# Start-up loads of the hybrid pool / RG-LRU / conformer step: a packed first transfer, finer first splits, an earlier norm close and coarser output pieces

A Trainium2 kernel in Tile, reviewed for correctness before it was run.

## The reference

~~~python
import jax, jax.numpy as jnp
from jax import lax
import numpy as np
D_MODEL = 2048
BATCH = 1
SEQ = 256
DEPTH = 1
DEC_BATCH = 8
DEC_SEQ = 1
PAST_LEN = 2048
PAGE_SIZE = 128
POOL_WIDTH = D_MODEL // 4
POOL_WINDOWS = (2, 4, 8, 16)
POOL_GROUPS = len(POOL_WINDOWS)
POOL_GROUP_DIM = POOL_WIDTH // POOL_GROUPS
POOL_BUF = max(POOL_WINDOWS) - 1
LRU_WIDTH = D_MODEL // 2
LRU_BLOCKS = 8
LRU_BLOCK_DIM = LRU_WIDTH // LRU_BLOCKS
LRU_CONV = 4
LRU_C = 8.0
CONF_WIDTH = D_MODEL // 4
CONF_CONV = 31
D_FF = 4 * D_MODEL
N_BRANCH = 3
IN_COLS = POOL_WIDTH + 2 * LRU_WIDTH + 2 * CONF_WIDTH
EPS = 1e-6
kernel_name = "hybrid_pool_rglru_conformer_step"
def rms_norm(x, g):
    xf = x.astype(jnp.float32)
    y = xf * lax.rsqrt(jnp.mean(xf * xf, axis=-1, keepdims=True) + EPS)
    return (y * g.astype(jnp.float32)).astype(x.dtype)
def layer_norm(x, g, b):
    xf = x.astype(jnp.float32)
    mu = jnp.mean(xf, axis=-1, keepdims=True)
    var = jnp.mean(jnp.square(xf - mu), axis=-1, keepdims=True)
    y = (xf - mu) * lax.rsqrt(var + EPS)
    return (y * g.astype(jnp.float32) + b.astype(jnp.float32)).astype(x.dtype)
def causal_dwconv(buf, x, w, b):
    ext = jnp.concatenate([buf.astype(x.dtype), x], axis=1)
    out = lax.conv_general_dilated(
        ext, w[:, None, :].astype(x.dtype), window_strides=(1,), padding='VALID',
        dimension_numbers=('NWC', 'WIO', 'NWC'), feature_group_count=x.shape[-1])
    k1 = w.shape[0] - 1
    return out + b.astype(x.dtype), ext[:, ext.shape[1] - k1:]
def pool_mixer(u, buf, start_pos, w_grp, scale):
    B, T, P = u.shape
    ext = jnp.concatenate([buf.astype(u.dtype), u], axis=1)
    cs = jnp.cumsum(ext.astype(jnp.float32), axis=1)
    cs = jnp.concatenate([jnp.zeros((B, 1, P), jnp.float32), cs], axis=1)
    end = cs[:, POOL_BUF + 1:POOL_BUF + 1 + T]
    pos = (start_pos + jnp.arange(T)).astype(jnp.float32)
    pooled = []
    for gi, w in enumerate(POOL_WINDOWS):
        sl = slice(gi * POOL_GROUP_DIM, (gi + 1) * POOL_GROUP_DIM)
        s = end[:, :, sl] - cs[:, POOL_BUF + 1 - w:POOL_BUF + 1 - w + T, sl]
        cnt = jnp.minimum(jnp.float32(w), pos + 1.0)
        pooled.append(s / cnt[None, :, None])
    d = jnp.concatenate(pooled, axis=-1) - u.astype(jnp.float32)
    d = d.astype(u.dtype).reshape(B, T, POOL_GROUPS, POOL_GROUP_DIM)
    y = jnp.einsum('btgc,gcd->btgd', d, w_grp).reshape(B, T, P) * scale
    return y, ext[:, ext.shape[1] - POOL_BUF:]
def rg_lru(x, h0, start_pos, w_a, b_a, w_x, b_x, lam):
    B, T, R = x.shape
    xb = x.reshape(B, T, LRU_BLOCKS, LRU_BLOCK_DIM)
    gate_r = jax.nn.sigmoid((jnp.einsum('btnc,ncd->btnd', xb, w_a).reshape(B, T, R) + b_a).astype(jnp.float32))
    gate_i = jax.nn.sigmoid((jnp.einsum('btnc,ncd->btnd', xb, w_x).reshape(B, T, R) + b_x).astype(jnp.float32))
    log_a = -LRU_C * gate_r * jax.nn.softplus(-lam.astype(jnp.float32))
    reset = ((start_pos + jnp.arange(T)) == 0)[None, :, None]
    a = jnp.where(reset, 0.0, jnp.exp(log_a))
    mult = jnp.where(reset, 1.0, jnp.sqrt(-jnp.expm1(2.0 * log_a)))
    bterm = x.astype(jnp.float32) * gate_i * mult
    bterm = bterm.at[:, 0].add(a[:, 0] * h0.astype(jnp.float32))
    def combine(l, r):
        return (l[0] * r[0], r[0] * l[1] + r[1])
    _, h = lax.associative_scan(combine, (a, bterm), axis=1)
    return h, h[:, -1]
def hybrid_layer(x, pool_buf, lru_buf, lru_h, conf_buf, start_pos, W):
    (g_mix, w_in, w_pool_grp, pool_scale, w_pool_br, w_lru_conv, b_lru_conv,
     w_lru_a, b_lru_a, w_lru_x, b_lru_x, lru_lambda, w_lru_br, w_conf_conv,
     b_conf_conv, g_conf, b_conf, w_conf_br, w_gate, b_gate, w_out, g_mlp,
     w_up, w_down) = W
    xn = rms_norm(x, g_mix)
    z = xn @ w_in
    c0 = POOL_WIDTH
    c1 = c0 + LRU_WIDTH
    c2 = c1 + LRU_WIDTH
    c3 = c2 + CONF_WIDTH
    u_pool, u_lru, u_gel, c_a, c_b = z[..., :c0], z[..., c0:c1], z[..., c1:c2], z[..., c2:c3], z[..., c3:]
    y_pool, new_pool = pool_mixer(u_pool, pool_buf, start_pos, w_pool_grp, pool_scale)
    y_pool = y_pool @ w_pool_br
    xc, new_lru_buf = causal_dwconv(lru_buf, u_lru, w_lru_conv, b_lru_conv)
    h, h_last = rg_lru(xc, lru_h, start_pos, w_lru_a, b_lru_a, w_lru_x, b_lru_x, lru_lambda)
    y_lru = (h.astype(x.dtype) * jax.nn.gelu(u_gel, approximate=True)) @ w_lru_br
    v = c_a * jax.nn.sigmoid(c_b)
    vc, new_conf = causal_dwconv(conf_buf, v, w_conf_conv, b_conf_conv)
    y_conf = jax.nn.silu(layer_norm(vc, g_conf, b_conf)) @ w_conf_br
    gates = jax.nn.sigmoid(xn @ w_gate + b_gate)
    g_a, g_b, g_c = jnp.split(gates, N_BRANCH, axis=-1)
    x = x + (g_a * y_pool + g_b * y_lru + g_c * y_conf) @ w_out
    hid = jnp.square(jax.nn.relu(rms_norm(x, g_mlp) @ w_up))
    x = x + hid @ w_down
    return x, new_pool, new_lru_buf, h_last.astype(x.dtype), new_conf
def setup_inputs(seed: int = 0) -> dict:
    key = jax.random.key(seed)
    ks = jax.random.split(key, 40)
    f32 = jnp.float32
    def nrm(k, shape, scale):
        return jax.random.normal(k, shape, f32) * scale
    D, L = D_MODEL, DEPTH
    p = 1.0 / (1.0 + 0.0)
    a0 = jax.random.uniform(ks[0], (L, LRU_WIDTH), f32, 0.9, 0.999)
    s = a0 ** (1.0 / LRU_C)
    lru_lambda = jnp.log(s) - jnp.log1p(-s)
    return {
        "x_prompt": nrm(ks[1], (BATCH, SEQ, D), 1.0),
        "x_sample": nrm(ks[2], (DEC_BATCH, DEC_SEQ, D), 1.0),
        "state_pool": nrm(ks[3], (L, DEC_BATCH, POOL_BUF, POOL_WIDTH), 1.0),
        "state_lru_conv": nrm(ks[4], (L, DEC_BATCH, LRU_CONV - 1, LRU_WIDTH), 1.0),
        "state_lru_h": nrm(ks[5], (L, DEC_BATCH, LRU_WIDTH), 0.5),
        "state_conf_conv": nrm(ks[6], (L, DEC_BATCH, CONF_CONV - 1, CONF_WIDTH), 1.0),
        "g_mix": 1.0 + nrm(ks[7], (L, D), 0.05),
        "w_in": nrm(ks[8], (L, D, IN_COLS), D ** -0.5),
        "w_pool_grp": nrm(ks[9], (L, POOL_GROUPS, POOL_GROUP_DIM, POOL_GROUP_DIM), POOL_GROUP_DIM ** -0.5),
        "pool_scale": 1.0 + nrm(ks[10], (L, POOL_WIDTH), 0.1),
        "w_pool_br": nrm(ks[11], (L, POOL_WIDTH, D), POOL_WIDTH ** -0.5),
        "w_lru_conv": nrm(ks[12], (L, LRU_CONV, LRU_WIDTH), LRU_CONV ** -0.5),
        "b_lru_conv": nrm(ks[13], (L, LRU_WIDTH), 0.02),
        "w_lru_a": nrm(ks[14], (L, LRU_BLOCKS, LRU_BLOCK_DIM, LRU_BLOCK_DIM), LRU_BLOCK_DIM ** -0.5),
        "b_lru_a": nrm(ks[15], (L, LRU_WIDTH), 0.02),
        "w_lru_x": nrm(ks[16], (L, LRU_BLOCKS, LRU_BLOCK_DIM, LRU_BLOCK_DIM), LRU_BLOCK_DIM ** -0.5),
        "b_lru_x": nrm(ks[17], (L, LRU_WIDTH), 0.02),
        "lru_lambda": lru_lambda,
        "w_lru_br": nrm(ks[18], (L, LRU_WIDTH, D), LRU_WIDTH ** -0.5),
        "w_conf_conv": nrm(ks[19], (L, CONF_CONV, CONF_WIDTH), CONF_CONV ** -0.5),
        "b_conf_conv": nrm(ks[20], (L, CONF_WIDTH), 0.02),
        "g_conf": 1.0 + nrm(ks[21], (L, CONF_WIDTH), 0.05),
        "b_conf": nrm(ks[22], (L, CONF_WIDTH), 0.02),
        "w_conf_br": nrm(ks[23], (L, CONF_WIDTH, D), CONF_WIDTH ** -0.5),
        "w_gate": nrm(ks[24], (L, D, N_BRANCH * D), D ** -0.5),
        "b_gate": nrm(ks[25], (L, N_BRANCH * D), 0.02),
        "w_out": nrm(ks[26], (L, D, D), D ** -0.5),
        "g_mlp": 1.0 + nrm(ks[27], (L, D), 0.05),
        "w_up": nrm(ks[28], (L, D, D_FF), D ** -0.5),
        "w_down": nrm(ks[29], (L, D_FF, D), 0.5 * D_FF ** -0.5),
        "g_final": 1.0 + nrm(ks[30], (D,), 0.05),
    }
def reference(x_prompt, x_sample, state_pool, state_lru_conv, state_lru_h, state_conf_conv,
              g_mix, w_in, w_pool_grp, pool_scale, w_pool_br, w_lru_conv, b_lru_conv,
              w_lru_a, b_lru_a, w_lru_x, b_lru_x, lru_lambda, w_lru_br, w_conf_conv,
              b_conf_conv, g_conf, b_conf, w_conf_br, w_gate, b_gate, w_out, g_mlp,
              w_up, w_down, g_final):
    Bp = x_prompt.shape[0]
    dt = x_prompt.dtype
    xp, xs = x_prompt, x_sample
    pool_p, lconv_p, lh_p, cconv_p = [], [], [], []
    pool_s, lconv_s, lh_s, cconv_s = [], [], [], []
    for l in range(DEPTH):
        W = (g_mix[l], w_in[l], w_pool_grp[l], pool_scale[l], w_pool_br[l], w_lru_conv[l],
             b_lru_conv[l], w_lru_a[l], b_lru_a[l], w_lru_x[l], b_lru_x[l], lru_lambda[l],
             w_lru_br[l], w_conf_conv[l], b_conf_conv[l], g_conf[l], b_conf[l], w_conf_br[l],
             w_gate[l], b_gate[l], w_out[l], g_mlp[l], w_up[l], w_down[l])
        xp, a1, a2, a3, a4 = hybrid_layer(
            xp,
            jnp.zeros((Bp, POOL_BUF, POOL_WIDTH), dt),
            jnp.zeros((Bp, LRU_CONV - 1, LRU_WIDTH), dt),
            jnp.zeros((Bp, LRU_WIDTH), dt),
            jnp.zeros((Bp, CONF_CONV - 1, CONF_WIDTH), dt),
            0, W)
        pool_p.append(a1); lconv_p.append(a2); lh_p.append(a3); cconv_p.append(a4)
        xs, b1, b2, b3, b4 = hybrid_layer(
            xs, state_pool[l], state_lru_conv[l], state_lru_h[l], state_conf_conv[l],
            PAST_LEN, W)
        pool_s.append(b1); lconv_s.append(b2); lh_s.append(b3); cconv_s.append(b4)
    y_prompt = rms_norm(xp, g_final)
    y_sample = rms_norm(xs, g_final)
    return (y_prompt, y_sample,
            jnp.stack(pool_p), jnp.stack(lconv_p), jnp.stack(lh_p), jnp.stack(cconv_p),
            jnp.stack(pool_s), jnp.stack(lconv_s), jnp.stack(lh_s), jnp.stack(cconv_s))
_drawn_inputs = setup_inputs
def setup_inputs(seed=0):
    import zlib
    import numpy as np
    out = dict(_drawn_inputs(seed))
    spreads = {}
    factors = {'b_lru_a': 8.0,
     'b_lru_x': 7.645,
     'b_conf_conv': 4.512,
     'g_conf': 3.502,
     'b_conf': 8.0,
     'b_gate': 8.0,
     'g_mlp': 2.914}
    for name, (base, spread) in spreads.items():
        noise = np.random.default_rng([zlib.crc32(name.encode()), seed]).standard_normal(out[name].shape)
        drawn = base * np.exp(spread * noise) if base else spread * noise
        out[name] = __import__('jax').numpy.asarray(drawn.astype(out[name].dtype))
    for name, factor in factors.items():
        out[name] = (out[name] * factor).astype(out[name].dtype)
    return out
~~~

## The kernel before

This version passed the check below.

Parts that the change does not touch are left out, as marked.

~~~python
from contextlib import ExitStack
import numpy as np
import concourse.bass as bass
import concourse.tile as tile
from concourse import mybir
from concourse._compat import with_exitstack
F32 = mybir.dt.float32
F32R = mybir.dt.float32r
AF = mybir.ActivationFunctionType
ALU = mybir.AluOpType
AX = mybir.AxisListType
P = 128
D = 2048
TP = 256
TS = 8
N = TP + TS
KD = D // P
EPS = 1e-6
LN_EXP = "natural_log_exp_and_others"
ROOT = "abs_reciprocal_sqrt_and_small"
GELU_C = 1.5957691216057308
GELU_K = 0.044715
_PARAMS = [("pool_scale", 4), ("w_lru_conv", 32), ("b_lru_conv", 8), ("b_lru_a", 8),
           ("b_lru_x", 8), ("lru_lambda", 8), ("w_conf_conv", 124), ("b_conf_conv", 4), ("g_conf", 4),
           ("b_conf", 4), ("b_gate", 48), ("g_mlp", 16), ("g_final", 16), ("count", 16)]
PCOL, _at = {}, 0
for _n, _c in _PARAMS:
    PCOL[_n] = (_at, _at + _c)
    _at += _c
NPAR = _at
S_POOL, S_LC, S_CC, S_H = 0, 512, 768, 1760
S_IN = 1824
O_POOL, O_LC, O_CC, O_H = 1824, 1884, 1908, 2028
S_OUT = 2036
CH = 1024
NRAW = 6
NHI = 4
LRU_AT = ((4, 1), (4, 3), (4, 5), (4, 6))
WARM = 8
DUAL = 4
AHEAD = 3
X_AT = {0: (4,), 1: (5,), 2: (6, 7), 3: (8, 9), 4: (10, 11), 5: (12, 13), 6: (14, 15)}
def weight_plan():
    groups = [("w_in", 0, 16, m) for m in (1, 2, 0, 3, 4, 6, 5)]
    for g in range(4):
        groups += [("w_gate", 0, 16, t) for t in ((0, 4, 1), (5,), (2, 6), (3, 7))[g]]
        groups += [("w_pool_br", 0, 4, g), ("w_lru_br", 0, 8, g)]
    for g in range(4):
        groups += [("w_gate", 0, 16, 8 + g)]
        groups += [("w_conf_br", 0, 4, m) for m in ((), (), (0, 1), (2, 3))[g]]
    groups += [("w_out", 0, 16, m) for m in range(4)]
    for q in range(4):
        groups += [("w_up", 0, 16, q * 4 + m) for m in range(4)]
        groups += [("w_down", q * 16, 16, m) for m in range(4)]
    chunks = [("dual", 0, k, CH) for k in range(DUAL)]
    for gi, (name, _, k, m) in enumerate(groups):
        for c in range(DUAL // 2 if gi < 2 else 0, k // 2):
            chunks.append(("dense", gi, c, CH))
            if name == "w_in" and (m, c) in LRU_AT:
                chunks.append(("lru", LRU_AT.index((m, c)), 0, 512))
            if (name, m) == ("w_gate", 0) and c == 3:
                chunks += [("grp", 0, 0, 512), ("none", 0, 0, 0)]
    return groups, chunks
@with_exitstack
def hybrid_step(ctx: ExitStack, tc: tile.TileContext, x_in, par_in, st_in, wall, y_out, st_out):
    nc = tc.nc
    cpool = ctx.enter_context(tc.tile_pool(name="cpool", bufs=1))
    psum = ctx.enter_context(tc.tile_pool(name="psum", bufs=8, space=bass.MemoryType.PSUM))
    ctx.enter_context(tc.manual_schedule())
    def f(ap):
        return ap.bitcast(F32)
    raw = cpool.tile([P, NRAW, CH], F32, name="raw")
    whi = cpool.tile([P, NHI, CH], F32R, name="whi")
    wlo = cpool.tile([P, NHI, CH], F32R, name="wlo")
    qtmp = cpool.tile([P, 16 * N], F32, name="qtmp", tag="Q")
    GX = cpool.tile([P, KD + KD * N], F32, name="GX")
    X = GX[:, KD:].rearrange("p (k n) -> p k n", k=KD)
    A = cpool.tile([P, 32, N], F32R, name="A")
    B = [cpool.tile([P, 8, N], F32, name=f"tmp{i}", tag=f"B{i}") for i in range(4)]
    sums = cpool.tile([P, 16, N], F32R, name="sums", tag="L")
    G = cpool.tile([P, 24, N], F32, name="G")
    par = cpool.tile([P, NPAR], F32, name="par")
    st = cpool.tile([P, S_OUT], F32, name="st")
    rstd = cpool.tile([P, N], F32, name="rstd")
    ones = cpool.tile([P, P], F32, name="ones")
    ones_r = cpool.tile([P, P], F32R, name="ones_r")
    eps = cpool.tile([P, 1], F32, name="eps")
    sp = cpool.tile([P, 16], F32, name="sp")
    gfin = cpool.tile([P, KD], F32, name="gfin")
    def pv(name, i=None, n=1):
        a, b = PCOL[name]
        return par[:, a:b] if i is None else par[:, a + i:a + i + n]
    def acc():
        return psum.tile([P, 512], F32, name="acc", tag="acc")
# ... lines 95 to 97 left out
    done = set()
    groups, chunks = weight_plan()
    n_pairs = len(chunks) // 2
    def dma_pair(p):
        s = (2 * p) % NRAW
        if p >= n_pairs:
            return
        if chunks[2 * p][3] == chunks[2 * p + 1][3] == CH:
            nc.sync.dma_start(raw[:, s:s + 2, :], wall[p].rearrange("p (a c) -> p a c", a=2))
        else:
            for h in range(2):
                if chunks[2 * p + h][3]:
                    dma_part(2 * p + h, 0, chunks[2 * p + h][3])
    def dma_part(c, a, b):
        nc.sync.dma_start(raw[:, c % NRAW, a:b], wall[c // 2, :, c % 2 * CH + a:c % 2 * CH + b])
    def dma_x(a, b, eng=nc.sync):
        a, b = KD * (a > 0) + a * N, KD + b * N
        eng.dma_start(GX[:, a:b], x_in[:, a:b])
    def split(j, half=None):
        if j >= len(chunks) or not chunks[j][3]:
            return
        r, h, lo = raw[:, j % NRAW, :], whi[:, j % NHI, :], wlo[:, j % NHI, :]
        s = slice(0, chunks[j][3])
        if half is not None:
            s = slice(half * 512, half * 512 + 512)
        nc.scalar.copy(h[:, s], r[:, s])
        nc.vector.tensor_tensor(lo[:, s], r[:, s], f(h[:, s]), op=ALU.subtract)
    def sent(x):
        return x.rearrange("p (t j) -> p j t", t=2)
    def halves(x):
        return x.rearrange("p (t j) -> p t j", t=2)
    def res(ps):
        return ps[:, :N].rearrange("p (j t) -> p t j", t=2)
    def spread(prompt, sample, ps, f):
        r, h = res(ps), N // 2
        for d, a, t in ((prompt[:, :h], r[:, 0, :], slice(0, h)), (prompt[:, h:], r[:, 1, :TP - h], slice(h, TP)),
                        (sample, r[:, 1, TP - h:], slice(TP, N))):
            nc.vector.tensor_tensor(d, a, f[:, t], op=ALU.mult)
    def mm3(ps, whi_t, wlo_t, xh, xl, first, last):
        xh, xl = sent(xh), sent(xl)
        nc.tensor.matmul(ps[:, :N], whi_t, xh, start=first, stop=False)
        nc.tensor.matmul(ps[:, :N], whi_t, xl, start=False, stop=False)
        nc.tensor.matmul(ps[:, :N], wlo_t, xh, start=False, stop=last)
# ... lines 141 to 150 left out
    def mark(q, flag):
        stage(q, "none", 0.0, [lambda: done.add(flag)], 0)
    def later(n, fn):
        delayed.append((now[0] + n, fn))
    def run_bg():
# ... lines 156 to 162 left out
        for q, todo in queues.items():
            while todo and ready_at[q] <= now[0]:
                if isinstance(todo[0], str):
                    if todo[0] not in done:
                        break
                    todo.pop(0)
# ... lines 169 to 173 left out
                if eng != "none":
                    credit[eng] -= cost
                if not fns:
                    todo.pop(0)
                    ready_at[q] = now[0] + gap
    def spend(**kw):
        for e, c in kw.items():
            credit[e] -= c
    def root_seed(dst, ps, scale, load=True):
        if load:
            nc.scalar.preload_act_table_set(LN_EXP)
        nc.scalar.activation(dst, ps, AF.Ln, bias=eps, scale=scale)
        nc.scalar.activation(dst, dst, AF.Exp, scale=-0.5)
    def inverse_root(dst, ps, scale, t):
        root_seed(dst, ps, scale)
        nc.vector.tensor_tensor(t, dst, dst, op=ALU.mult)
        nc.vector.scalar_tensor_tensor(t, ps, EPS / scale, t, op0=ALU.add, op1=ALU.mult)
        nc.vector.tensor_scalar(t, t, -0.5 * scale, 1.5, op0=ALU.mult, op1=ALU.add)
        nc.vector.tensor_tensor(dst, dst, t, op=ALU.mult)
    def rms_close(total, hi, lo):
        split_plain(hi, lo, total)
        spend(dve=0.35, act=0.4)
        def close():
            ps = total_mm(hi, lo)
            inverse_root(rstd, ps[:, :N], 1.0, G[:, 9, :])
            spend(dve=1.4, act=0.8)
        later(1, close)
    def total_mm(hi, lo):
        ps = acc()
        nc.tensor.matmul(ps[:, :N], ones_r, hi, start=True, stop=False)
        nc.tensor.matmul(ps[:, :N], ones_r, lo, start=False, stop=True)
        return ps
    def split_scaled(hi, lo, x, g, dve=False):
        if dve:
            nc.vector.tensor_scalar(hi, x, g, None, op0=ALU.mult)
        else:
            nc.scalar.activation(hi, x, AF.Copy, scale=g)
        nc.vector.scalar_tensor_tensor(lo, x, g, f(hi), op0=ALU.mult, op1=ALU.subtract)
    def split_plain(hi, lo, x):
        nc.scalar.copy(hi, x)
        nc.vector.tensor_tensor(lo, x, f(hi), op=ALU.subtract)
    for k in range(DUAL):
        dma_x(k, k + 1, nc.scalar)
    for h in range(2):
        dma_part(0, h * 512, h * 512 + 512)
    dma_part(1, 0, CH)
    nc.vector.memset(ones, 1.0 / D)
    nc.vector.memset(f(ones_r), 1.0 / D)
    nc.vector.memset(eps, EPS)
    nc.scalar.preload_act_table_set(LN_EXP)
    warm = acc()
    for _ in range(WARM):
        nc.tensor.matmul(warm[:, :P], ones, ones, start=True, stop=True)
    dma_part(2, 0, CH)
    for c in range(3, 6):
        dma_x(2 * c - 2, 2 * c)
        dma_part(c, 0, CH)
    el = B[0].rearrange("p a n -> p (a n)")[:, :8 * (TP + 3)].rearrange("p (a n) -> p a n", a=8)
    nc.gpsimd.memset(el[:, :, 0:3], 0.0)
    nc.gpsimd.memset(vext[:, :, 0:30], 0.0)
    nc.gpsimd.memset(pext[:, :, 0:15], 0.0)
    sq4 = G[:, 20:24, :]
    def x_tile(k):
        split_scaled(A[:, k, :], A[:, 16 + k, :], X[:, k, :], GX[:, k:k + 1], k < 2)
    def x_squares(j):
        t = sq4 if j == 0 else G[:, 4 * (j % 2):4 * (j % 2) + 4, :]
        nc.scalar.activation(t, X[:, 4 * j:4 * j + 4, :], AF.Square)
        spend(act=1.1)
        def add():
            nc.vector.tensor_tensor(sq4, sq4, t, op=ALU.add)
            spend(dve=1.25)
        if j:
            later(1, add)
    def x_sum():
        nc.vector.tensor_tensor(sq4[:, 0:2, :], sq4[:, 0:2, :], sq4[:, 2:4, :], op=ALU.add)
        nc.vector.tensor_tensor(sq4[:, 0, :], sq4[:, 0, :], sq4[:, 1, :], op=ALU.add)
        spend(dve=1.2)
    def x_rms():
        rms_close(sq4[:, 0, :], sums[:, 0, :], sums[:, 1, :])
        later(2, lru_x_scale)
    def softplus():
        sc = G[:, 8, :]
        t0, t1, t2, w, t4 = (sc[:, 8 * i:8 * i + 8] for i in range(5))
        lam = pv("lru_lambda")
        nc.scalar.activation(t0, lam, AF.Abs)
        nc.scalar.activation(w, t0, AF.Exp, scale=-1.0)
        nc.vector.tensor_scalar(t0, w, 2.0, None, op0=ALU.add)
        nc.vector.reciprocal(t1, t0)
        nc.vector.tensor_scalar(t4, lam, -1.0, 0.0, op0=ALU.mult, op1=ALU.max)
        eng = nc.gpsimd
        eng.tensor_tensor(t0, w, t1, op=ALU.mult)
        eng.tensor_tensor(t1, t0, t0, op=ALU.mult)
        terms = 10
        eng.memset(t2, 2.0 / (2 * terms + 1))
        for i in range(terms - 1, -1, -1):
            eng.tensor_tensor(t2, t2, t1, op=ALU.mult)
            eng.tensor_scalar(t2, t2, 1.0, 2.0 / (2 * i + 1), op0=ALU.mult, op1=ALU.add)
        eng.tensor_tensor(t2, t2, t0, op=ALU.mult)
        eng.tensor_tensor(t2, t2, t4, op=ALU.add)
        eng.tensor_scalar(sp[:, 0:8], t2, 4.0, 0.0, op0=ALU.mult, op1=ALU.add)
        eng.tensor_scalar(sp[:, 8:16], t2, -8.0, 0.0, op0=ALU.mult, op1=ALU.add)
    st_lc = st[:, S_LC:S_LC + 256].rearrange("p (c b k) -> p c b k", c=8, b=8)
    st_cc = st[:, S_CC:S_CC + 992].rearrange("p (c b k) -> p c b k", c=4, b=8)
    st_po = st[:, S_POOL:S_POOL + 512].rearrange("p (c b k) -> p c b k", c=4, b=8)
    st_h = st[:, S_H:S_H + 64].rearrange("p (c b) -> p c b", c=8)
    XC = G[:, 0:8, :]
    W = 15 + TP
    TM, GEL, RA, _ = B
    H = RA
    l_at = []
    def LH(s):
        if not l_at:
            l_at.append(cpool.tile([P, 16, N], F32R, name="LH", tag="L"))
        return l_at[0][:, s, :]
    def two(c):
        return slice(2 * c, 2 * c + 2)
    def lru_x_copy(ct, ps):
        nc.vector.tensor_copy(halves(CT[:, ct, :]), res(ps))
        spend(dve=0.42)
    def lru_x_scale():
        for d, c in ((el[:, 0:4, 3:], slice(0, TP)), (st_lc[:, 0:4, :, 3], slice(TP, N))):
            nc.vector.tensor_tensor(d, CT[:, :, c], rstd[:, None, c].to_broadcast([P, 4, d.shape[2]]), op=ALU.mult)
        spend(dve=1.4)
        lru_conv(range(4))
# ... lines 298 to 301 left out
    L = []
    def lru_conv(cts):
        if not taps:
            taps.append(cpool.tile([P, 16, N], F32, name="taps", tag="L"))
        w0 = PCOL["w_lru_conv"][0]
        cs = slice(cts[0], cts[0] + len(cts))
        def first(ct):
            w = w0 + 4 * ct + 3
            nc.scalar.activation(XC[:, ct, :TP], el[:, ct, 3:], AF.Identity, bias=pv("b_lru_conv", ct),
                                 scale=par[:, w:w + 1])
        def product(ct, k, dst):
            w = w0 + 4 * ct + k
            nc.scalar.activation(dst[:, ct, :TP], el[:, ct, k:k + TP], AF.Copy, scale=par[:, w:w + 1])
        def gather(src):
            nc.vector.tensor_tensor(XC[:, cs, :TP], XC[:, cs, :TP], src[:, cs, :TP], op=ALU.add)
# ... lines 317 to 323 left out
    def lru_conv_sample():
        tmp = CT.rearrange("p c n -> p (c n)")[:, :256].rearrange("p (c b k) -> p c b k", c=8, b=8)
        xs = XC[:, :, TP:N]
        def products():
            wb = pv("w_lru_conv").rearrange("p (c k) -> p c k", c=8)[:, :, None, :].to_broadcast([P, 8, 8, 4])
            nc.gpsimd.tensor_tensor(tmp, st_lc, wb, op=ALU.mult)
            nc.gpsimd.tensor_copy(st[:, O_LC:O_LC + 24].rearrange("p (c k) -> p c k", c=8), el[:, :, TP:TP + 3])
        def sums():
            nc.vector.tensor_reduce(xs, tmp, op=ALU.add, axis=AX.X)
            nc.vector.tensor_tensor(xs, xs, pv("b_lru_conv")[:, :, None].to_broadcast([P, 8, 8]), op=ALU.add)
        stage("lru", "pool", 1.0, [products])
        stage("lru", "dve", 0.5, [sums])
    def stage_split(q, n, hi, lo, x, gap=1):
        stage(q, "act", 0.65, [lambda i=i: nc.scalar.copy(hi(i), x(i)) for i in range(n)])
        stage(q, "dve", 0.71, [lambda i=i: nc.vector.tensor_tensor(lo(i), x(i), f(hi(i)), op=ALU.subtract)
                               for i in range(n)], gap)
    def xc_parts(s):
        if not L:
            L.append(cpool.tile([P, 16, N], F32R, name="xcs", tag="L"))
        return L[0][:, s, :]
    def lo_two(t, at=8):
        return lambda c: xc_parts(slice(at + 2 * c, at + 2 * c + 2))
    def hi_two(t):
        return lambda c: xc_parts(slice(2 * c, 2 * c + 2))
    def lru_gate_mm(ct, c, j):
        assert "xc" in done
        hi, lo = whi[:, c % NHI, :], wlo[:, c % NHI, :]
        out = []
        for t in range(2):
            s = slice((2 * j + t) * P, (2 * j + t + 1) * P)
            ps = acc()
            mm3(ps, hi[:, s], lo[:, s], xc_parts(ct), xc_parts(8 + ct), True, True)
            out.append(ps)
        nc.scalar.activation(halves(RA[:, ct, :]), res(out[0]), AF.Sigmoid, bias=pv("b_lru_a", ct))
        nc.scalar.activation(halves(TM[:, ct, :]), res(out[1]), AF.Sigmoid, bias=pv("b_lru_x", ct))
        spend(act=1.0)
        if ct % 2:
            def times():
                nc.vector.tensor_tensor(XC[:, ct - 1:ct + 1, :], XC[:, ct - 1:ct + 1, :], TM[:, ct - 1:ct + 1, :],
                                        op=ALU.mult)
                spend(dve=0.71)
            later(1, times)
    def lru_tail():
        S = []
        def scratch():
            S.append(cpool.tile([P, 16, N], F32, name="lscr", tag="L")[:, 0:8, :])
# ... lines 370 to 376 left out
        def root(c):
            if not S:
                scratch()
            nc.scalar.activation(S[0][:, two(c), :], TM[:, two(c), :], AF.Sqrt)
# ... lines 381 to 390 left out
        def sample():
# ... lines 392 to 394 left out
            nc.gpsimd.tensor_copy(st_h, hs)
            nc.gpsimd.tensor_copy(st[:, O_H:O_H + 8], H[:, :, TP - 1])
        c4 = range(4)
        stage("lru", "act", 0.52, [lambda ct=ct: tanh(ct) for ct in range(8)], 0)
# ... lines 399 to 424 left out
    CT = G[:, 12:16, :]
    SG = G[:, 16:20, :]
    VC = G[:, 20:24, :]
    def cb_evac(ct, ps):
        nc.vector.tensor_tensor(halves(SG[:, ct, :]), res(ps), halves(rstd), op=ALU.mult)
        spend(dve=0.43)
        if ct == 3:
            later(1, lambda: nc.scalar.activation(SG, SG, AF.Sigmoid))
            later(2, scaled)
    def scaled():
        nc.vector.tensor_tensor(SG, SG, rstd[:, None, :].to_broadcast([P, 4, N]), op=ALU.mult)
        spend(dve=1.25)
    def ca_evac(ct, ps):
        spread(vext[:, ct, 30:], st_cc[:, ct, :, 30], ps, SG[:, ct, :])
        spend(dve=0.5)
    def conf():
        wc = PCOL["w_conf_conv"][0]
        g4 = range(4)
        def start(ct):
            nc.scalar.activation(VC[:, ct, :TP], vext[:, ct, 30:], AF.Identity, bias=pv("b_conf_conv", ct),
                                 scale=par[:, wc + 31 * ct + 30:wc + 31 * ct + 31])
        def product(ct, k, dst):
            w = wc + 31 * ct + k
            nc.scalar.activation(dst[:, ct, :TP], vext[:, ct, k:k + TP], AF.Copy, scale=par[:, w:w + 1])
        def gather(src):
            nc.vector.tensor_tensor(VC[:, :, :TP], VC[:, :, :TP], src[:, :, :TP], op=ALU.add)
        tmp = CT.rearrange("p c n -> p (c n)")[:, :992].rearrange("p (c b k) -> p c b k", c=4, b=8)
        vs = VC[:, :, TP:N]
        def products():
            wb = pv("w_conf_conv").rearrange("p (c k) -> p c k", c=4)[:, :, None, :].to_broadcast([P, 4, 8, 31])
            nc.gpsimd.tensor_tensor(tmp, st_cc, wb, op=ALU.mult)
            nc.gpsimd.tensor_copy(st[:, O_CC:O_CC + 120].rearrange("p (c k) -> p c k", c=4), vext[:, :, TP:TP + 30])
        def sums():
            nc.vector.tensor_reduce(vs, tmp, op=ALU.add, axis=AX.X)
            nc.vector.tensor_tensor(vs, vs, pv("b_conf_conv")[:, :, None].to_broadcast([P, 4, 8]), op=ALU.add)
        def total(src):
            nc.vector.tensor_tensor(CT[:, 0:2, :], src[:, 0:2, :], src[:, 2:4, :], op=ALU.add)
            nc.vector.tensor_tensor(CT[:, 0, :], CT[:, 0, :], CT[:, 1, :], op=ALU.add)
# ... lines 463 to 510 left out
    DU = G[:, 8:12, :]
    q_at = []
    def Q(s):
        if not q_at:
            q_at.append(cpool.tile([P, 16, N], F32R, name="Q", tag="Q"))
        return q_at[0][:, s, :]
    def pooling():
# ... lines 518 to 524 left out
        def rows():
            nc.gpsimd.tensor_copy(st[:, O_POOL:O_POOL + 60].rearrange("p (c k) -> p c k", c=4),
                                  pext[:, :, TP:TP + 15])
        def diff(gi):
# ... lines 529 to 540 left out
        stage("pool", "dve", 0.8, [lambda gi=gi: diff(gi) for gi in range(4)])
        stage_split("pool", 2, lambda c: Q(slice(2 * c, 2 * c + 2)), lambda c: Q(slice(8 + 2 * c, 10 + 2 * c)), lambda c: DU[:, 2 * c:2 * c + 2, :])
        mark("pool", "pool")
    def grp_mm(c):
        assert "pool" in done
        hi, lo = whi[:, c % NHI, :], wlo[:, c % NHI, :]
        for gi in range(4):
            s = slice(gi * P, (gi + 1) * P)
            ps = acc()
            mm3(ps, hi[:, s], lo[:, s], Q(gi), Q(8 + gi), True, True)
            nc.scalar.activation(halves(DU[:, gi, :]), res(ps), AF.Copy, scale=pv("pool_scale", gi))
        stage_split("pool", 2, lambda c: Q(slice(2 * c, 2 * c + 2)), lambda c: Q(slice(8 + 2 * c, 10 + 2 * c)), lambda c: DU[:, 2 * c:2 * c + 2, :])
        mark("pool", "grp")
    M = []
    def bpart(k):
        if not M:
            M.extend(cpool.tile([P, 8, N], F32R, name=f"xn2{i}", tag=f"B{i}") for i in range(4))
# ... lines 558 to 568 left out
    def partial(k):
        return (TM if k < 8 else RA)[:, k % 8, :]
    def gate_evac(br, g, m, ps):
        assert {"b_term", "grp"} <= done and (br != 1 or g % 2 == 0 or "lru" in done) and ("conf" in done or br < 2 or g < 3)
# ... lines 573 to 577 left out
        spend(dve=0.43)
        later(1 + m // 2, rest)
    def branch_evac(br, g, m, ps):
        assert "grp" in done and (br < 1 or "lru" in done) and (br < 2 or "conf" in done)
# ... lines 582 to 588 left out
        if br == 2:
            nc.gpsimd.tensor_tensor(t, t, partial(k), op=ALU.add)
            spend(pool=0.8)
            later_split(*merged(k), t, 1)
    def later_split(hi, lo, x, n):
        def one():
            nc.scalar.copy(hi, x)
            spend(act=0.4)
        def other():
            nc.vector.tensor_tensor(lo, x, f(hi), op=ALU.subtract)
            spend(dve=0.35)
        later(n, one)
        later(n + 1, other)
    sq2 = G[:, 20, :]
    def out_evac(m, ps):
        nc.vector.tensor_tensor(halves(X[:, m, :]), halves(X[:, m, :]), res(ps), op=ALU.add)
        spend(dve=0.4)
        hi, lo = bpart(m)
        def one():
            nc.scalar.activation(hi, X[:, m, :], AF.Copy, scale=pv("g_mlp", m))
            square_add(m)
            spend(act=0.8)
        def other():
            nc.vector.scalar_tensor_tensor(lo, X[:, m, :], pv("g_mlp", m), f(hi),
                                           op0=ALU.mult, op1=ALU.subtract)
            spend(dve=0.35)
        later(m % 4 // 2, one)
        later(m % 4 // 2 + 1, other)
        if m == KD - 1:
            later(4, lambda: rms_close(sq2, A[:, 0, :], A[:, 16, :]))
    def square_add(m, add=True):
        t = sq2 if m == 0 else G[:, 21 + m % 3, :]
        nc.scalar.activation(t, X[:, m, :], AF.Square)
        if m and add:
# ... lines 623 to 627 left out
    def up_evac(q, m, ps):
        hi, lo = hid(q, m)
        t = G[:, m % 8, :]
        nc.vector.scalar_tensor_tensor(halves(t), res(ps), 0.0, halves(rstd), op0=ALU.max, op1=ALU.mult)
        spend(dve=0.4)
        def one():
            nc.scalar.activation(t, t, AF.Square)
            nc.scalar.copy(hi, t)
            spend(act=0.8)
        def other():
            nc.vector.tensor_tensor(lo, t, f(hi), op=ALU.subtract)
            spend(dve=0.35)
        later(1 + m % 4 // 2, one)
        later(2 + m % 4 // 2, other)
    def half(h):
        return slice(h * (N // 2), (h + 1) * (N // 2))
    def down_evac(q, m, ps):
        if (q, m) == (3, KD - 1):
            for h in range(2):
                nc.vector.tensor_tensor(X[:, m, half(h)], X[:, m, half(h)], res(ps)[:, h, :], op=ALU.add)
                later(0, lambda h=h: nc.scalar.activation(G[:, 21 + m % 3, half(h)], X[:, m, half(h)], AF.Square))
            return
        nc.vector.tensor_tensor(halves(X[:, m, :]), halves(X[:, m, :]), res(ps), op=ALU.add)
        spend(dve=0.4)
        if q == 3:
            def rest():
                square_add(m, m < KD - 2)
                nc.scalar.activation(X[:, m, :], X[:, m, :], AF.Copy, scale=gfin[:, m:m + 1])
            later(0 if m >= KD - 4 else 1 + m % 4 // 2, rest)
    def group(gi):
        name, k0, _, m = groups[gi]
        if name == "w_in":
            def rhs(i):
                return A[:, i, :], A[:, 16 + i, :]
# ... lines 662 to 681 left out
    def after(gi):
        name, _, _, m = groups[gi]
        if name == "w_in":
            if m == 2:
                lru_conv(range(4, 8))
# ... lines 687 to 689 left out
                mark("lru", "xc")
            elif m == 5:
                conf()
            elif m == 0:
                pooling()
            elif m in (3, 4):
                if m == 4:
                    gelu(0)
                    gelu(2)
                    stage_split("lru", 4, lambda c: LH(two(c)), lambda c: LH(slice(8 + 2 * c, 10 + 2 * c)),
                                lambda c: GEL[:, two(c), :])
                    mark("lru", "lru")
    def dual_mm(k):
        rhs, _ = group(0)
        xh, xl = rhs(k)
        def one(b, w, x, first):
            ps = dual[b // 4][b % 4]
            nc.tensor.matmul(ps[:, :N], w[:, k % NHI, b * P:(b + 1) * P], sent(x), start=first, stop=False)
        products = ((whi, xh, k == 0), (whi, xl, False), (wlo, xh, False))
        if k == 0:
            for w, x, first in products:
                for b in range(8):
                    one(b, w, x, first)
        else:
            for b in range(8):
                for w, x, first in products:
                    one(b, w, x, first)
    def tile_mm(i, c, kt, m, rhs, pss, stop):
        s = slice(kt * 512 + m * P, kt * 512 + (m + 1) * P)
        xh, xl = rhs(2 * c + kt)
        mm3(pss[m], whi[:, i % NHI, s], wlo[:, i % NHI, s], xh, xl, c == 0 and kt == 0, stop)
    x_tile(0)
    split(0, 0)
    split(0, 1)
    for k in (1, 2):
        x_tile(k)
        split(k)
    x_tile(3)
    dma_x(10, 12)
    dma_part(6, 0, CH)
    dma_x(12, 14)
    dma_part(7, 0, CH)
    dma_x(14, 16)
    dual = [[acc() for _ in range(4)] for _ in range(2)]
    pss = None
    for i, ch in enumerate(chunks):
        now[0] = i
        split(i + AHEAD)
        if i == 12:
            softplus()
            nc.vector.tensor_scalar(gfin, pv("g_final"), -0.5, None, op0=ALU.mult)
        if i % 2 == 0:
            dma_pair((i + 8) // 2)
        if i == 2:
            nc.sync.dma_start(par, par_in)
            nc.sync.dma_start(st[:, :S_IN], st_in)
        for k in X_AT.get(i, ()):
            x_tile(k)
        kind, gi, c, _ = ch
        if kind == "dual":
            dual_mm(c)
        elif kind == "dense":
            rhs, fn = group(gi)
            n = groups[gi][2] // 2
            if gi < 2:
                pss = dual[gi]
            elif c == 0:
                pss = [acc() for _ in range(4)]
            if i < len(chunks) - 2:
                for kt in range(2):
                    for m in range(4):
                        tile_mm(i, c, kt, m, rhs, pss, c == n - 1 and kt == 1)
            elif i == len(chunks) - 1:
                for m in range(4):
                    for b in range(4):
                        tile_mm(i - 1 + b // 2, c - 1 + b // 2, b % 2, m, rhs, pss, b == 3)
            if c == n - 1:
                for m in range(4):
                    fn(m, pss[m])
                after(gi)
        elif kind == "lru":
            for j in range(2):
                lru_gate_mm(2 * gi + j, i, j)
            if gi == 3:
                lru_tail()
        elif kind == "grp":
            grp_mm(i)
        if i == len(chunks) - 4:
            nc.scalar.preload_act_table_set(ROOT)
        if i == 140:
            nc.gpsimd.dma_start(st_out, st)
        if 5 <= i < 9:
            x_squares(i - 5)
        if i == 9:
            later(0, x_sum)
        if i == 10:
            later(0, x_rms)
        run_bg()
    while delayed:
        now[0] += 1
        run_bg()
    assert not any(queues.values())
    n = N // 2
    ps = [acc(), acc()]
    for h in range(2):
        for k, t in enumerate((20, 21 + (KD - 2) % 3, 21 + (KD - 1) % 3)):
            nc.tensor.matmul(ps[h][:, half(h)], ones, G[:, t, half(h)], start=k == 0, stop=k == 2)
    Y = raw.rearrange("p a c -> p (a c)")[:, :KD * N].rearrange("p (h k n) -> p h k n", h=2, k=KD)
    sq, t, total, late = (G[:, 9 + i, :] for i in range(4))
    early = acc()
    for h in range(2):
        nc.scalar.activation(rstd[:, half(h)], ps[h][:, half(h)], AF.Abs_reciprocal_sqrt, bias=eps)
        nc.scalar.activation(sq[:, half(h)], rstd[:, half(h)], AF.Square)
    nc.scalar.activation(X[:, KD - 1, :], X[:, KD - 1, :], AF.Copy, scale=gfin[:, KD - 1:KD])
    c = half(0)
    nc.vector.scalar_tensor_tensor(t[:, c], ps[0][:, c], EPS, sq[:, c], op0=ALU.add, op1=ALU.mult)
    nc.vector.scalar_tensor_tensor(early[:, c], t[:, c], -3.0, rstd[:, c], op0=ALU.add, op1=ALU.mult)
    c = half(1)
    nc.scalar.activation(total[:, c], ps[1][:, c], AF.Identity, bias=eps)
    nc.gpsimd.tensor_tensor(t[:, c], total[:, c], sq[:, c], op=ALU.mult)
    nc.gpsimd.tensor_scalar(t[:, c], t[:, c], 1.0, -3.0, op0=ALU.mult, op1=ALU.add)
    nc.gpsimd.tensor_tensor(late[:, c], t[:, c], rstd[:, c], op=ALU.mult)
    pieces = [(0, a, b) for a, b in ((0, 2), (2, 5), (5, 10), (10, 16))]
    pieces += [(1, a, b) for a, b in ((0, 6), (6, 11), (11, 14), (14, 16))]
    for i, (h, a, b) in enumerate(pieces):
        by = (early, late)[h]
        nc.vector.tensor_tensor(Y[:, h, a:b, :], X[:, a:b, half(h)],
                                by[:, None, half(h)].to_broadcast([P, b - a, n]), op=ALU.mult)
        (nc.sync, nc.scalar)[i % 2].dma_start(y_out[:, h, a:b, :], Y[:, h, a:b, :])
def _vec(a):
    return a.reshape(-1, P).T
def _taps(a):
    k, c = a.shape
    return a.reshape(k, c // P, P).transpose(2, 1, 0).reshape(P, -1)
def _rows(a, pad):
    b, r, c = a.shape
    out = np.zeros((P, c // P, b, r + pad), a.dtype)
    out[..., :r] = a.reshape(b, r, c // P, P).transpose(3, 2, 0, 1)
    return out.reshape(P, -1)
def _stream(w):
    groups, chunks = weight_plan()
    out = np.zeros((len(chunks) // 2, P, 2, CH), w["w_in"].dtype)
    blocks = np.stack([w["w_lru_a"], w["w_lru_x"]], 1)
    for i, (kind, gi, c, n) in enumerate(chunks):
        if kind == "dense":
            name, k0, _, m = groups[gi]
            a = w[name][(k0 + 2 * c) * P:(k0 + 2 * c + 2) * P, m * 512:(m + 1) * 512].reshape(2, P, 512)
        elif kind == "dual":
            a = np.concatenate([w["w_in"][c * P:(c + 1) * P, m * 512:(m + 1) * 512] for m in (1, 2)], 1)[None]
        elif kind == "lru":
            a = blocks[2 * gi:2 * gi + 2].reshape(4, P, P)
        elif kind == "grp":
            a = w["w_pool_grp"]
        else:
            continue
        out[i // 2, :, i % 2, :n] = a.transpose(1, 0, 2).reshape(P, n)
    return out.reshape(-1, P, 2 * CH)
def kernel(**inputs):
    import concourse.bacc as _bacc
    from concourse.bass_utils import run_bass_kernel_spmd as _run
    a = {n: np.asarray(v) for n, v in inputs.items()}
    tok = np.concatenate([a["x_prompt"][0], a["x_sample"][:, 0]], 0)
    x = np.concatenate([_vec(a["g_mix"][0]), tok.reshape(N, KD, P).transpose(2, 1, 0).reshape(P, KD * N)], 1)
    count = np.array([1.0 / (t + 1) for t in range(16)], np.float32)
    par = []
    for n, _ in _PARAMS:
        if n == "count":
            par.append(np.broadcast_to(count, (P, 16)))
        elif n in ("w_lru_conv", "w_conf_conv"):
            par.append(_taps(a[n][0]))
        else:
            par.append(_vec(a[n].reshape(-1)))
    par = np.ascontiguousarray(np.concatenate(par, 1))
    st = np.ascontiguousarray(np.concatenate([
        _rows(a["state_pool"][0], 1), _rows(a["state_lru_conv"][0], 1), _rows(a["state_conf_conv"][0], 1),
        _rows(a["state_lru_h"][0][:, None, :], 0)], 1))
    wall = _stream({n: a[n][0] for n in ("w_in", "w_pool_grp", "w_pool_br", "w_lru_a", "w_lru_x", "w_lru_br",
                                         "w_conf_br", "w_gate", "w_out", "w_up", "w_down")})
    nc = _bacc.Bacc("TRN2", target_bir_lowering=False, num_devices=1)
    arrays = {"x_dram": x, "par_dram": par, "st_dram": st, "wall_dram": wall}
    args = [nc.dram_tensor(n, v.shape, mybir.dt.from_np(v.dtype), kind="ExternalInput").ap()
            for n, v in arrays.items()]
    args.append(nc.dram_tensor("y_dram", (P, 2, KD, N // 2), F32, kind="ExternalOutput").ap())
    args.append(nc.dram_tensor("so_dram", (P, S_OUT), F32, kind="ExternalOutput").ap())
    with tile.TileContext(nc) as tc:
        hybrid_step(tc, *args)
    r = _run(nc, [arrays], core_ids=[0])
    y, so = r.results[0]["y_dram"], r.results[0]["so_dram"]
    y = y.reshape(P, 2, KD, N // 2).transpose(1, 3, 2, 0).reshape(N, D)
    yp = np.ascontiguousarray(y[:TP])[None]
    ys = np.ascontiguousarray(y[TP:])[:, None]
    def rows_s(at, c, k):
        v = so[:, at:at + c * TS * k].reshape(P, c, TS, k)[..., 1:]
        return np.ascontiguousarray(v.transpose(2, 3, 1, 0).reshape(1, TS, k - 1, c * P))
    def rows_p(at, c, k):
        v = so[:, at:at + c * k].reshape(P, c, k)
        return np.ascontiguousarray(v.transpose(2, 1, 0).reshape(1, 1, k, c * P))
    h_s = np.ascontiguousarray(so[:, S_H:S_H + 64].reshape(P, 8, TS).transpose(2, 1, 0).reshape(1, TS, 1024))
    h_p = np.ascontiguousarray(so[:, O_H:O_H + 8].T.reshape(1, 1, 1024))
    return (yp, ys, rows_p(O_POOL, 4, 15), rows_p(O_LC, 8, 3), h_p, rows_p(O_CC, 4, 30),
            rows_s(S_POOL, 4, 16), rows_s(S_LC, 8, 4), h_s, rows_s(S_CC, 4, 31))
~~~

## The change

The change shortens the kernel's ramp-up. The norm gain, the first token tile and the first 512 weight columns are packed into one DRAM array, `first_in`, which two early DMAs land in the last `raw` slot, viewed as `head`. The first split into high and low parts therefore starts sooner and runs its first 512 columns in 256-column steps, with a few more warm-up matmuls to cover the wait. The mean-square close moves one trip earlier with a longer wait before its matmul, and the output is written in six pieces instead of eight.

~~~diff
--- before.py
+++ after.py
@@ -35,9 +35,9 @@
 CH = 1024
 NRAW = 6
 NHI = 4
 LRU_AT = ((4, 1), (4, 3), (4, 5), (4, 6))
-WARM = 8
+WARM = 11
 DUAL = 4
 AHEAD = 3
 X_AT = {0: (4,), 1: (5,), 2: (6, 7), 3: (8, 9), 4: (10, 11), 5: (12, 13), 6: (14, 15)}
 def weight_plan():
@@ -61,9 +61,9 @@
             if (name, m) == ("w_gate", 0) and c == 3:
                 chunks += [("grp", 0, 0, 512), ("none", 0, 0, 0)]
     return groups, chunks
 @with_exitstack
-def hybrid_step(ctx: ExitStack, tc: tile.TileContext, x_in, par_in, st_in, wall, y_out, st_out):
+def hybrid_step(ctx: ExitStack, tc: tile.TileContext, first_in, x_in, par_in, st_in, wall, y_out, st_out):
     nc = tc.nc
     cpool = ctx.enter_context(tc.tile_pool(name="cpool", bufs=1))
     psum = ctx.enter_context(tc.tile_pool(name="psum", bufs=8, space=bass.MemoryType.PSUM))
     ctx.enter_context(tc.manual_schedule())
@@ -112,15 +112,18 @@
         nc.sync.dma_start(raw[:, c % NRAW, a:b], wall[c // 2, :, c % 2 * CH + a:c % 2 * CH + b])
     def dma_x(a, b, eng=nc.sync):
         a, b = KD * (a > 0) + a * N, KD + b * N
         eng.dma_start(GX[:, a:b], x_in[:, a:b])
-    def split(j, half=None):
+    head = raw[:, NRAW - 1, :]
+    HX, HW = KD, KD + N
+    def split(j, s=None):
         if j >= len(chunks) or not chunks[j][3]:
             return
         r, h, lo = raw[:, j % NRAW, :], whi[:, j % NHI, :], wlo[:, j % NHI, :]
-        s = slice(0, chunks[j][3])
-        if half is not None:
-            s = slice(half * 512, half * 512 + 512)
+        if s is None:
+            s = slice(0, chunks[j][3])
+        elif s.stop <= 512:
+            r = head[:, HW:HW + 512]
         nc.scalar.copy(h[:, s], r[:, s])
         nc.vector.tensor_tensor(lo[:, s], r[:, s], f(h[:, s]), op=ALU.subtract)
     def sent(x):
         return x.rearrange("p (t j) -> p j t", t=2)
@@ -189,16 +192,16 @@
         nc.vector.tensor_tensor(t, dst, dst, op=ALU.mult)
         nc.vector.scalar_tensor_tensor(t, ps, EPS / scale, t, op0=ALU.add, op1=ALU.mult)
         nc.vector.tensor_scalar(t, t, -0.5 * scale, 1.5, op0=ALU.mult, op1=ALU.add)
         nc.vector.tensor_tensor(dst, dst, t, op=ALU.mult)
-    def rms_close(total, hi, lo):
+    def rms_close(total, hi, lo, wait=1):
         split_plain(hi, lo, total)
         spend(dve=0.35, act=0.4)
         def close():
             ps = total_mm(hi, lo)
             inverse_root(rstd, ps[:, :N], 1.0, G[:, 9, :])
             spend(dve=1.4, act=0.8)
-        later(1, close)
+        later(wait, close)
     def total_mm(hi, lo):
         ps = acc()
         nc.tensor.matmul(ps[:, :N], ones_r, hi, start=True, stop=False)
         nc.tensor.matmul(ps[:, :N], ones_r, lo, start=False, stop=True)
@@ -211,12 +214,13 @@
         nc.vector.scalar_tensor_tensor(lo, x, g, f(hi), op0=ALU.mult, op1=ALU.subtract)
     def split_plain(hi, lo, x):
         nc.scalar.copy(hi, x)
         nc.vector.tensor_tensor(lo, x, f(hi), op=ALU.subtract)
-    for k in range(DUAL):
+    for a, b in ((0, HW + 256), (HW + 256, HW + 512)):
+        nc.sync.dma_start(head[:, a:b], first_in[:, a:b])
+    for k in (1, 0, 2, 3):
         dma_x(k, k + 1, nc.scalar)
-    for h in range(2):
-        dma_part(0, h * 512, h * 512 + 512)
+    dma_part(0, 512, CH)
     dma_part(1, 0, CH)
     nc.vector.memset(ones, 1.0 / D)
     nc.vector.memset(f(ones_r), 1.0 / D)
     nc.vector.memset(eps, EPS)
@@ -233,9 +237,10 @@
     nc.gpsimd.memset(vext[:, :, 0:30], 0.0)
     nc.gpsimd.memset(pext[:, :, 0:15], 0.0)
     sq4 = G[:, 20:24, :]
     def x_tile(k):
-        split_scaled(A[:, k, :], A[:, 16 + k, :], X[:, k, :], GX[:, k:k + 1], k < 2)
+        x, g = (X[:, k, :], GX[:, k:k + 1]) if k else (head[:, HX:HW], head[:, 0:1])
+        split_scaled(A[:, k, :], A[:, 16 + k, :], x, g, k < 2)
     def x_squares(j):
         t = sq4 if j == 0 else G[:, 4 * (j % 2):4 * (j % 2) + 4, :]
         nc.scalar.activation(t, X[:, 4 * j:4 * j + 4, :], AF.Square)
         spend(act=1.1)
@@ -248,10 +253,10 @@
         nc.vector.tensor_tensor(sq4[:, 0:2, :], sq4[:, 0:2, :], sq4[:, 2:4, :], op=ALU.add)
         nc.vector.tensor_tensor(sq4[:, 0, :], sq4[:, 0, :], sq4[:, 1, :], op=ALU.add)
         spend(dve=1.2)
     def x_rms():
-        rms_close(sq4[:, 0, :], sums[:, 0, :], sums[:, 1, :])
-        later(2, lru_x_scale)
+        rms_close(sq4[:, 0, :], sums[:, 0, :], sums[:, 1, :], 2)
+        later(3, lru_x_scale)
     def softplus():
         sc = G[:, 8, :]
         t0, t1, t2, w, t4 = (sc[:, 8 * i:8 * i + 8] for i in range(5))
         lam = pv("lru_lambda")
@@ -718,10 +723,10 @@
         s = slice(kt * 512 + m * P, kt * 512 + (m + 1) * P)
         xh, xl = rhs(2 * c + kt)
         mm3(pss[m], whi[:, i % NHI, s], wlo[:, i % NHI, s], xh, xl, c == 0 and kt == 0, stop)
     x_tile(0)
-    split(0, 0)
-    split(0, 1)
+    for a, b in ((0, 256), (256, 512), (512, CH)):
+        split(0, slice(a, b))
     for k in (1, 2):
         x_tile(k)
         split(k)
     x_tile(3)
@@ -781,9 +786,8 @@
         if 5 <= i < 9:
             x_squares(i - 5)
         if i == 9:
             later(0, x_sum)
-        if i == 10:
             later(0, x_rms)
         run_bg()
     while delayed:
         now[0] += 1
@@ -808,10 +812,10 @@
     nc.scalar.activation(total[:, c], ps[1][:, c], AF.Identity, bias=eps)
     nc.gpsimd.tensor_tensor(t[:, c], total[:, c], sq[:, c], op=ALU.mult)
     nc.gpsimd.tensor_scalar(t[:, c], t[:, c], 1.0, -3.0, op0=ALU.mult, op1=ALU.add)
     nc.gpsimd.tensor_tensor(late[:, c], t[:, c], rstd[:, c], op=ALU.mult)
-    pieces = [(0, a, b) for a, b in ((0, 2), (2, 5), (5, 10), (10, 16))]
-    pieces += [(1, a, b) for a, b in ((0, 6), (6, 11), (11, 14), (14, 16))]
+    pieces = [(0, a, b) for a, b in ((0, 3), (3, 8), (8, 16))]
+    pieces += [(1, a, b) for a, b in ((0, 8), (8, 13), (13, 16))]
     for i, (h, a, b) in enumerate(pieces):
         by = (early, late)[h]
         nc.vector.tensor_tensor(Y[:, h, a:b, :], X[:, a:b, half(h)],
                                 by[:, None, half(h)].to_broadcast([P, b - a, n]), op=ALU.mult)
@@ -865,9 +869,10 @@
         _rows(a["state_lru_h"][0][:, None, :], 0)], 1))
     wall = _stream({n: a[n][0] for n in ("w_in", "w_pool_grp", "w_pool_br", "w_lru_a", "w_lru_x", "w_lru_br",
                                          "w_conf_br", "w_gate", "w_out", "w_up", "w_down")})
     nc = _bacc.Bacc("TRN2", target_bir_lowering=False, num_devices=1)
-    arrays = {"x_dram": x, "par_dram": par, "st_dram": st, "wall_dram": wall}
+    w0 = a["w_in"][0][:P, 512:1024]
+    arrays = {"first_dram": np.ascontiguousarray(np.concatenate([x[:, :KD + N], w0], 1)), "x_dram": x, "par_dram": par, "st_dram": st, "wall_dram": wall}
     args = [nc.dram_tensor(n, v.shape, mybir.dt.from_np(v.dtype), kind="ExternalInput").ap()
             for n, v in arrays.items()]
     args.append(nc.dram_tensor("y_dram", (P, 2, KD, N // 2), F32, kind="ExternalOutput").ap())
     args.append(nc.dram_tensor("so_dram", (P, S_OUT), F32, kind="ExternalOutput").ap())
~~~

## The check

The check is the build for the chip, then a run in the instruction-level simulator with its race detector on. The run must end, and the outputs must be finite and agree with the reference within bounds. The ways it can end:

A. it passes
B. a data race: two accesses to the same memory (SBUF, PSUM or DRAM) that nothing orders, a PSUM bank conflict among them
C. a semaphore race: a wait that different increments can meet, or an increment or clear that is not ordered with a wait and can change what the wait sees
D. deadlock or hang: instructions wait on each other for ever, whether the build finds the cycle, the simulator stops, or the run times out
E. NaN or inf turns up in an output or on the way
F. wrong values: finite, but they differ from the reference by more than the check allows
G. a read of memory that was never written or still holds another tile's data, or an access out of bounds
H. the build refuses the kernel: no space, an operand or instruction that the hardware rules do not allow, or a check of the builder such as low-precision accumulation
I. the chip stops the program with an error

## The review, before the run

**`head`, the place that deserves the least trust.** `head = raw[:, NRAW - 1, :]` is slot 5 of `raw`, not a buffer of its own. Its writers and readers, in the order in which the code issues them, are these:

1. `nc.sync.dma_start(head[:, a:b], first_in[:, a:b])` writes columns 0:536 and 536:792.
2. The unchanged loop `for c in range(3, 6)` reaches c = 5 and calls `dma_part(5, 0, CH)`. Since 5 % 6 = 5, this writes `raw[:, 5, 0:1024]`, all of `head`.
3. Much later come `x_tile(0)`, which reads `head[:, HX:HW]` and `head[:, 0:1]`, and the splits of `(0, 256)` and `(256, 512)`, which read `head[:, HW:HW + 512]`.

The framework derives its waits from program order. Step 2 waits for step 1, and the reads in step 3 wait for their latest writer, which is chunk 5's DMA. The accesses are ordered, so no race arises, but the order is wrong: the packed data is overwritten before anything reads it. The old code was safe because slot 5 held nothing before chunk 5. Chunks 6 and 7 reuse slots 0 and 1, but their loads are issued after the splits that read those slots. Chunk 5's load was not moved in the same way.

**What is read instead.** Chunks 0 to 3 are `dual`, chunk 4 is `("dense", 0, 2)` and chunk 5 is `("dense", 0, 3)`. Slot 5 therefore holds `w_in` rows 768 to 1023, columns 512 to 1023.
- The gain becomes `w_in[768+p, 512]`, and the tokens become `w_in[768+p, 528:792]`.
- Both are about 2048^-0.5 = 0.022, so `A[:, 0, :]` is about 5e-4 where it should be of order 1.
- One of 16 contraction tiles is effectively lost from every `w_in` and `w_gate` product, a relative error near sqrt(1/16) = 25%.
- The first half of chunk 0's weights is also wrong, though it only multiplies that nearly zero tile.
- The pool, convolution and LRU states and both y outputs inherit the error. The mean square reads `X` from `GX`, so the norm is right, and everything stays finite.

**Checked and found safe:**
- Packing: HW = 16 + 264 = 280 and 280 + 512 = 792 ≤ 1024. `w0` takes rows 0:128 and columns 512:1024, which matches the first half of `dual` chunk 0 (m = 1).
- `split`: 512-wide `lru` and `grp` chunks pass `s=None` and never reach the `head` branch. The slice (512, CH) reads `raw[:, 0]`, loaded by `dma_part(0, 512, CH)`.
- `GX`: `dma_x(0, 1)` still loads the gain columns and tile 0. The order (1, 0, 2, 3) changes only timing, because `x_tile(1)` comes after all four in the program.
- Arguments: `first_dram` is first in `arrays` and `first_in` is first in the signature.
- Norm close: `x_sum` and `x_rms` are both queued at i = 9 in that order, behind the last `add`, due at 9. `close` is at 9 + 2 = 11 and `lru_x_scale` at 9 + 3 = 12, the same trips as before. `lru_x_copy` runs at the end of group 0, i = 9.
- `sums` is still the first tile of tag L to be written, one trip earlier.
- PSUM: `WARM = 11` repeats a closed matmul into the same bank, so no bank is added.
- Output pieces: 0-3-8-16 and 0-8-13-16 each cover 16 tiles without overlap.
- Uninitialised reads: every byte of slot 5 read through `head` has been written, only with the wrong data. No deadlock is visible: of the accesses to slot 5, the second write waits only on the first.

Chances: A 3%, B 2%, C 0.5%, D 1%, E 1%, F 91%, G 1%, H 0.5%, I 0%.

Forecast: F

## The result

The version gave wrong values.

~~~text
output 0 (1, 256, 2048): relative error 2.627e-01 (under 2e-2 is asked for); farthest at (0, 171, 7): 1.234190583229065 for -0.11477246135473251
output 1 (8, 1, 2048): relative error 1.191e-01 (under 2e-2 is asked for); farthest at (2, 0, 645): -0.7850847840309143 for -1.2894539833068848
output 2 (1, 1, 15, 512): relative error 2.524e-01 (under 2e-2 is asked for); farthest at (0, 0, 3, 186): 0.2218616008758545 for 1.2606345415115356
output 3 (1, 1, 3, 1024): relative error 2.590e-01 (under 2e-2 is asked for); farthest at (0, 0, 0, 460): 0.8788684010505676 for 1.8170801401138306
output 4 (1, 1, 1024): relative error 2.453e-01 (under 2e-2 is asked for); farthest at (0, 0, 892): -0.6504603028297424 for -1.3395593166351318
output 5 (1, 1, 30, 512): relative error 2.635e-01 (under 2e-2 is asked for); farthest at (0, 0, 18, 18): -1.2596898078918457 for -2.041395902633667
output 6 (1, 8, 15, 512): relative error 6.227e-02 (under 2e-2 is asked for); farthest at (0, 0, 14, 435): 2.325153112411499 for 3.2961745262145996
output 7 (1, 8, 3, 1024): relative error 1.395e-01 (under 2e-2 is asked for); farthest at (0, 5, 2, 684): -0.6048750281333923 for 0.30148911476135254
output 8 (1, 8, 1024): relative error 3.285e-02 (under 2e-2 is asked for); farthest at (0, 1, 217): 0.5115525722503662 for 0.6990782022476196
output 9 (1, 8, 30, 512): relative error 2.584e-02 (under 2e-2 is asked for); farthest at (0, 2, 29, 176): 2.0744199752807617 for 1.406306505203247
~~~

## The repair

A later version passed the same check. Against the failing version:

~~~diff
--- before.py
+++ after.py
@@ -223,19 +223,19 @@
     dma_part(1, 0, CH)
     nc.vector.memset(ones, 1.0 / D)
     nc.vector.memset(f(ones_r), 1.0 / D)
     nc.vector.memset(eps, EPS)
     nc.scalar.preload_act_table_set(LN_EXP)
     warm = acc()
     for _ in range(WARM):
         nc.tensor.matmul(warm[:, :P], ones, ones, start=True, stop=True)
     dma_part(2, 0, CH)
-    for c in range(3, 6):
+    for c in (3, 4):
         dma_x(2 * c - 2, 2 * c)
         dma_part(c, 0, CH)
     el = B[0].rearrange("p a n -> p (a n)")[:, :8 * (TP + 3)].rearrange("p (a n) -> p a n", a=8)
     nc.gpsimd.memset(el[:, :, 0:3], 0.0)
     nc.gpsimd.memset(vext[:, :, 0:30], 0.0)
     nc.gpsimd.memset(pext[:, :, 0:15], 0.0)
     sq4 = G[:, 20:24, :]
     def x_tile(k):
         x, g = (X[:, k, :], GX[:, k:k + 1]) if k else (head[:, HX:HW], head[:, 0:1])
@@ -724,18 +724,20 @@
         xh, xl = rhs(2 * c + kt)
         mm3(pss[m], whi[:, i % NHI, s], wlo[:, i % NHI, s], xh, xl, c == 0 and kt == 0, stop)
     x_tile(0)
     for a, b in ((0, 256), (256, 512), (512, CH)):
         split(0, slice(a, b))
     for k in (1, 2):
         x_tile(k)
         split(k)
     x_tile(3)
+    dma_x(8, 10)
+    dma_part(5, 0, CH)
     dma_x(10, 12)
     dma_part(6, 0, CH)
     dma_x(12, 14)
     dma_part(7, 0, CH)
     dma_x(14, 16)
     dual = [[acc() for _ in range(4)] for _ in range(2)]
     pss = None
     for i, ch in enumerate(chunks):
         now[0] = i
~~~

## Which parts matter

Each of these was run through the same check:

- only the part of the repair at lines 232 to 232 (from `for c in range(3, 6):`) of the failing version: read memory that it had not written, or went out of bounds ("RuntimeError: Attempt to read data for sbuf tensor raw_63 (id: 6) accessed memory that's partially uninitialized")
- only the part of the repair at lines 733 to 733 (from `dma_x(10, 12)`) of the failing version: gave wrong values, as before

## Why

The fault is a buffer used twice in the wrong program order. The line `head = raw[:, NRAW - 1, :]` places the packed first transfer in slot 5 of `raw`. Slot 5 is also where chunk 5 of the weight stream goes, because `dma_part` writes `raw[:, c % NRAW, a:b]` and 5 % 6 = 5.

Code order in the failing version:
1. `nc.sync.dma_start(head[:, a:b], first_in[:, a:b])` fills columns 0:792 of slot 5.
2. `for c in range(3, 6):` ends with c = 5, and `dma_part(c, 0, CH)` writes all 1024 columns of the same slot.
3. Only then do `x_tile(0)` and the `split` calls on (0, 256) and (256, 512) read through `head`.

Each access is ordered with the one before it, so the race detector has nothing to report. Every byte read has been written, so the memory check has nothing to report either. The reads simply return chunk 5.

Chunk 5 is `("dense", 0, 3)`: `w_in` rows 768 to 1023, columns 512 to 1023. Gain and tokens are thus taken from weights of size about 2048^-0.5 = 0.022, and `A[:, 0, :]` shrinks to about 5e-4 instead of order 1. One of 16 contraction tiles vanishes from the products with `w_in` and `w_gate`, a relative error near sqrt(1/16) = 0.25. The prompt outputs agree: 2.627e-01, 2.524e-01, 2.590e-01, 2.453e-01 and 2.635e-01.

The sample states fit as well. In outputs 6, 7 and 9 only the newest row is computed and the older ones are copied from the input. For output 6 the estimate is 0.25 / sqrt(15) = 0.065 (reported 6.227e-02). For output 7 it is 0.25 / sqrt(3) = 0.144 (reported 1.395e-01). The farthest points of outputs 6, 7 and 9 lie at rows 14, 2 and 29, the last rows.

The repair has two halves. `for c in (3, 4):` removes the early overwrite. `dma_part(5, 0, CH)` after `x_tile(0)`, the three splits of chunk 0 and `x_tile(3)` loads chunk 5 once `head` has been read, so the load now waits for those reads. This cures the fault; it does not hide it.

The runs of parts show that both halves are needed. With only the loop shortened, nothing loads chunk 5 into slot 5, so columns 792 to 1023 are never written before `split(5)` at i = 2 (AHEAD = 3) reads the whole slot. That fits the message about `raw_63` being "partially uninitialized". With only the later loads added, the early overwrite remains, and the values are wrong as before.

`dma_x(8, 10)` moves because it shared the shortened loop body. `GX` does not share storage with `head`, so its place is not part of the fault, but it must still be issued once, since `x_tile(8)` and `x_tile(9)` read it. A repair that moves `dma_part(5, 0, CH)` alone and leaves `dma_x(8, 10)` early was not run.

The repair leaves `WARM = 11`, the finer splits, the `dma_x` order, the norm close and the output pieces as they were. Since that version passed, they did not cause the failure.

The evidence does not settle why output 1 stands at 1.191e-01, below output 0. Exact state rows diluting the sample branches is plausible, but no run isolates it.

## On a chip

A chip should give the same wrong values: the program itself places the second load of slot 5 before the reads, and the waits derived from that order enforce it, so a correct machine reads chunk 5. This rests on the code and the simulated result; no run on a chip is shown.

## The review in hindsight

The forecast was F, and the cause was named. The deciding step was to treat `head` as "slot 5 of `raw`, not a buffer of its own", to list its writers and readers in code order, and to carry the unchanged loop `for c in range(3, 6)` through to c = 5. The review then asked what the slot holds at the reads. Because the accesses are ordered and the wrong data is finite and fully written, it put a race, an uninitialised read and NaN at low chances.

The estimate "a relative error near sqrt(1/16) = 25%" matches the prompt outputs closely.

One small gap: the review says the states "inherit the error" without separating the prompt from the sample. The sample states consist mostly of copied rows, and the recurrent state also carries `state_lru_h`, so their errors are smaller, down to 2.584e-02 for output 9, not far above the 2e-2 bound. Dividing by the square root of the number of rows would have given 6% and 14% for outputs 6 and 7. This does not affect the letter.

## What to carry to other kernels

When a change borrows a slot of an existing ring for early data, list every later writer of that slot, including loops the diff does not touch, and check that each one stands after the last read of the borrowed data in program order. Derived waits keep the order that the code states; they do not correct it, so an overwrite that comes too early can show up as wrong finite values with no race, as it did here. When a load is moved to make room, check both sides: in the runs above, removing the early load alone left the slot partly unwritten, and adding the later one alone left the overwrite in place.
